# A change to a kernel

A Trainium2 kernel in raw Bass. Each change is traced through the code before it is run; then its result is given, and at the end why.

## The inputs

From the reference program:

~~~python
D_MODEL = 1024
BATCH = 1
SEQ = 2048
DEPTH = 2
DEC_BATCH = 8
DEC_SEQ = 4
PAST_LEN = 2048
PAGE_SIZE = 128
A_HEADS = 8
A_KV_HEADS = 2
A_GROUP = A_HEADS // A_KV_HEADS
A_HEAD_DIM = 64
WINDOW = 128
A_ROT_DIM = A_HEAD_DIM // 4
ROPE_THETA_A = 500000.0
B_HEADS = 4
B_DK = 128
B_DV = 128
RET_CHUNK = 128
ROPE_THETA_B = 10000.0
EPS = 1e-6
A_WIDTH = A_HEADS * A_HEAD_DIM
A_KV_WIDTH = A_KV_HEADS * A_HEAD_DIM
B_QK_WIDTH = B_HEADS * B_DK
B_V_WIDTH = B_HEADS * B_DV
MIX_WIDTH = A_WIDTH + B_V_WIDTH
SPLITS = (A_WIDTH, A_KV_WIDTH, A_KV_WIDTH, A_WIDTH, B_QK_WIDTH, B_QK_WIDTH, B_V_WIDTH, B_V_WIDTH)
IN_WIDTH = A_WIDTH + 2 * A_KV_WIDTH + A_WIDTH + 2 * B_QK_WIDTH + 2 * B_V_WIDTH
kernel_name = 'hymba_swa_sink_retention_step'
_drawn_inputs = setup_inputs
def setup_inputs(seed: int = 0) -> dict:
    key = jax.random.key(seed)
    ks = jax.random.split(key, 11)
    w_buf = min(WINDOW, PAST_LEN)
    f32 = jnp.float32
    return {
        'x_prompt': jax.random.normal(ks[0], (BATCH, SEQ, D_MODEL), f32),
        'x_sample': jax.random.normal(ks[1], (DEC_BATCH, DEC_SEQ, D_MODEL), f32),
        'cache_swa_k': jax.random.normal(ks[2], (DEPTH, DEC_BATCH, w_buf, A_KV_HEADS, A_HEAD_DIM), f32),
        'cache_swa_v': jax.random.normal(ks[3], (DEPTH, DEC_BATCH, w_buf, A_KV_HEADS, A_HEAD_DIM), f32),
        'state_ret': 0.5 * jax.random.normal(ks[4], (DEPTH, DEC_BATCH, B_HEADS, B_DK, B_DV), f32),
        'w_in': jax.random.normal(ks[5], (DEPTH, D_MODEL, IN_WIDTH), f32) * (D_MODEL ** -0.5),
        'w_out': jax.random.normal(ks[6], (DEPTH, MIX_WIDTH, D_MODEL), f32) * (MIX_WIDTH ** -0.5),
        'norm_g': 1.0 + 0.02 * jax.random.normal(ks[7], (DEPTH, D_MODEL), f32),
        'q_norm_g': 1.0 + 0.02 * jax.random.normal(ks[8], (DEPTH, A_HEAD_DIM), f32),
        'k_norm_g': 1.0 + 0.02 * jax.random.normal(ks[9], (DEPTH, A_HEAD_DIM), f32),
        'sinks': 0.5 * jax.random.normal(ks[10], (DEPTH, A_HEADS), f32),
    }
def setup_inputs(seed=0):
    import zlib
    import numpy as np
    out = dict(_drawn_inputs(seed))
    spreads = {}
    factors = {'q_norm_g': 8.0, 'sinks': 47.389}
    for name, (base, spread) in spreads.items():
        noise = np.random.default_rng([zlib.crc32(name.encode()), seed]).standard_normal(out[name].shape)
        drawn = base * np.exp(spread * noise) if base else spread * noise
        out[name] = jnp.asarray(drawn.astype(out[name].dtype))
    for name, factor in factors.items():
        out[name] = (out[name] * factor).astype(out[name].dtype)
    return out
~~~

## The kernel

This version passes the check below. Parts that the changes do not touch are left out, as marked.

~~~python
import concourse.bass as bass
from concourse import mybir
from contextlib import ExitStack
F32 = mybir.dt.float32
F16 = mybir.dt.float16
BF16 = mybir.dt.bfloat16
I32 = mybir.dt.int32
U16 = mybir.dt.uint16
ALU = mybir.AluOpType
ACT = mybir.ActivationFunctionType
AX = mybir.AxisListType
D_MODEL, SEQ, DEPTH, DEC_BATCH, DEC_SEQ, PAST = 1024, 2048, 2, 8, 4, 2048
A_HEADS, A_KV, A_DIM, WINDOW = 8, 2, 64, 128
A_GROUP = A_HEADS // A_KV
ROT = A_DIM // 4
B_HEADS, DK, DV = 4, 128, 128
EPS = 1e-6
P = 128
KT = D_MODEL // P
TILES = SEQ // P
STEPS = TILES + 1
NS = DEC_BATCH * DEC_SEQ
ROWS = SEQ + NS
# ... lines 24 to 27 left out
N_B = 4 * 2 * DK
N_O = D_MODEL
SHIFT = 512
H_SCALE = 2.0 ** 10
# ... lines 32 to 56 left out
def constants():
# ... lines 58 to 62 left out
    for name, theta, half in (("a", 500000.0, ROT // 2), ("b", 10000.0, DK // 2)):
# ... lines 64 to 86 left out
    cols = np.zeros((P, 32))
# ... lines 88 to 90 left out
    for h in range(B_HEADS):
# ... lines 92 to 97 left out
        for o, x in ((12, qs * qs / DV), (16, qs), (20, ks)):
            cols[:, o + h] = np.tile(x, P // NS)
# ... lines 100 to 103 left out
class Step:
    def __init__(self, c, i=0, at=0):
        self.v, self.half, self.par = c + 2 * i, c // 2 + i, c % 2
        self.fixed = isinstance(i, int)
        self.sample = self.fixed and c == at
        self.first = self.fixed and c == (1 if at == 0 else 0)
        self.rows = NS if self.sample else P
        self.tile = self.v - 1 if not self.fixed or c > at else c
        self.col = SEQ if self.sample else self.tile * P
        self.c, self.i, self.at = c, i, at
    def __add__(self, d):
        return Step(self.c + d, self.i, self.at)
# ... lines 116 to 122 stand in the diff
    return Step(c, i, SAMPLE_AT)
class Chain:
    def __init__(self, eng, sem, links, times):
        self.eng, self.sem, self.links, self.base, self.n = eng, sem, links, times * links, 0
    def __call__(self, ins):
        self.n += 1
        ins.then_inc(self.sem, 1)
# ... lines 130 to 139 stand in the diff
    with ExitStack() as ctx:
        def sb(name, shape, dt=F32):
            return ctx.enter_context(nc.sbuf_tensor(name, shape, dt))
        def sem(name):
            return ctx.enter_context(nc.semaphore(name))
        hT = sb("hT", [P, 2, KT, ROWS], F16)
        w_a = sb("w_a", [P, SHIFT + KT * N_A])
        w_b = sb("w_b", [P, SHIFT + KT * N_B])
        land = sb("land", [P, 2, 2 * A_W + 2 * KV_W])
        mix = sb("mix", [P, 2, A_W])
        r1 = sb("r1", [P, 4096])
        r2 = sb("r2", [P, 4384])
# ... lines 152 to 155 left out
        t_cols, eye = sb("t_cols", [P, 32]), sb("eye", [P, P])
# ... lines 157 to 167 left out
        cs = {k: sb(f"cs_{k}", [P, 8]) for k in ("A", "B0", "B1", "O")}
        ss, rs, rt = sb("ss", [P, 10]), sb("rs", [P, 2, 10]), sb("rt", [P, 10])
# ... lines 170 to 176 stand in the diff
        knew = r1[:, 3072:3072 + 2 * NS].rearrange("p (g n) -> p g n", g=2)
        stS = r1[:, 0:2048].rearrange("p (h b v) -> p h b v", h=2, b=DEC_BATCH)
# ... lines 179 to 182 left out
        xt_ = r1[:, 2048:4096].rearrange("p (b n) -> p b n", b=2)
# ... lines 184 to 193 left out
        osq = r2[:, 640:896]
        state = r2[:, 896:1152]
# ... lines 196 to 204 stand in the diff
        xh = land[:, 1, 0:1024].bitcast(F16).rearrange("p (e n) -> p e n", e=2)
        xjunk = land[:, 0, 0:1024]
        PA, PB, TK, S0, S1, X0, X1, OB = (
            ctx.enter_context(nc.psum_tensor(n, [P, 512], F32))
# ... lines 209 to 215 stand in the diff
        w_max, w_all, w_sc, qk_ld = sem("w_max"), sem("w_allreduced"), sem("w_scales"), sem("qk_gains_loaded")
        w_hi, w_lo = sem("w_hi"), sem("w_lo")
        a_qk, a_tk, a_te = sem("a_qk_ready"), sem("a_transposed"), sem("a_transposes_out")
        s_ct, s_ce = sem("cached_keys_transposed"), sem("cached_keys_out")
        qk_hi, qk_lo = sem("qk_hi"), sem("qk_lo")
        a_s, a_sm, a_ex = sem("a_scores"), sem("a_masked"), sem("a_probs")
        a_pt, a_po, a_pv, a_mx = sem("a_probsT"), sem("a_probsT_out"), sem("a_pv"), sem("a_mixed")
        a_pl = sem("a_probsT_lo")
        b_qk, b_tk, b_te = sem("b_qk_ready"), sem("b_transposed"), sem("b_transposes_out")
        b_st, b_dm, b_o = sem("b_scoresT"), sem("b_decayed"), sem("b_out")
        b_su, b_sq, b_mx, b_vb = sem("b_state"), sem("b_squares"), sem("b_mixed"), sem("b_vbd")
        mix_out = (sem("mix_out0"), sem("mix_out1"))
        kv_out, st_out, sts_out = sem("kv_out"), sem("state_out"), sem("sample_state_out")
        kvs_out, kc_out = sem("kv_sample_out"), sem("cache_shift_out")
        ckv_ld, sts_ld = sem("cache_loaded"), sem("sample_state_loaded")
        mx_ld, x_ld = (sem("mixed_loaded0"), sem("mixed_loaded1")), (sem("x_loaded0"), sem("x_loaded1"))
        y_out = (sem("y_out0"), sem("y_out1"))
# ... lines 233 to 240 stand in the diff
        ch_ams, ch_bo, ch_om = sem("chain_a_mix_sample"), sem("chain_b_out"), sem("chain_o_scale")
        ch_ou, ch_p, ch_h = sem("chain_o_unscale"), sem("chain_prologue"), sem("chain_h")
        ch_l, ch_asp = sem("chain_layer"), sem("chain_a_softmax_prompt")
        ch_g, ch_v, ch_sr = sem("chain_gains"), sem("chain_v"), sem("chain_sample_rope")
# ... lines 245 to 253 left out
            return (L * 2 + hb(ph)) * STEPS + s.v
        def hn(L, s):
# ... lines 256 to 265 stand in the diff
            return mT[s.par if s.fixed and s.c < SAMPLE_AT else 1 - s.par]
        def mh_of(s):
# ... lines 268 to 275 stand in the diff
            return (s.par + 1) % 2 if ph == "B0" else s.par
        def mix_count(ph, L, s):
            p = lpar(ph, s)
            return L * MIX_OUT[p] + MIX_OUT0[ph][p] + s.half + 1
        def piece(ph, L, s, p):
            if s.sample:
                return L * PIECES + PIECE0[ph] + 2 * s.at
            n = 3 if ph == "A" else 2
            if s.fixed and s.c < s.at:
                return L * PIECES + PIECE0[ph] + s.c * n + p
            return L * PIECES + PIECE0[ph] + 1 - n + s.v * n + p
# ... lines 287 to 293 left out
            return PP[PIECE0[ph] % 2][j * NS:(j + 1) * NS, :]
        def apiece(ph, L, s, p):
# ... lines 296 to 301 stand in the diff
            return SLOT[kind][:, :].bitcast(F16)[:, run(o, n)]
        def raw(kind, k, c=None):
# ... lines 304 to 306 left out
        def wparts(L, kind, k=KT, c=0):
            before = sum(W_CHUNKS[b] for b in BLOCKS[:BLOCKS.index(kind)])
            return L * sum(W_CHUNKS.values()) + before + k * len(CH[kind]) + c
        def hcols(s):
            return slice(s.col, s.col + s.rows) if s.fixed else bass.ds(s.col, P)
        def alone(eng, semaphore, value):
            eng.wait_ge(semaphore, value)
            eng.sem_inc(alone_count, 1)
        win = w_in.rearrange("l (k p) n -> l p k n", p=P)
        wout = w_out.rearrange("l (k p) n -> l p k n", p=P)
        def load_weights(eng, kind, layer):
            def cols(k, c0, n):
# ... lines 319 to 339 left out
        def _(pe):
            def proj(ph, L, s, p, k0, k1):
# ... lines 342 to 344 left out
                if k0 == 0:
                    pe.wait_ge(dve_piece, j)
# ... lines 347 to 353 stand in the diff
                            lhs = mT_of(s)[:, part * KT + k, 0:s.rows]
                        else:
# ... lines 356 to 362 left out
            def proj_sample(ph, L):
                s = Step(0) if ph == "A" else mid(SAMPLE_AT)
                j0 = piece(ph, L, s, 0)
                pe.wait_ge(dve_piece, j0 + 1 if ph == "A" else j0)
# ... lines 367 to 373 stand in the diff
                        if ph == "A":
                            cols = [w16(ph, k, c, wpart) for c in range(3)]
                        else:
                            cols = [w16(ph, k, c, wpart)[:, o:o + 256] for c in range(2) for o in (0, 256)]
# ... lines 378 to 489 left out
            def b_OS(ph, L, s):
# ... lines 491 to 512 left out
                for h in range(2):
# ... lines 514 to 518 left out
                    else:
# ... lines 520 to 535 stand in the diff
                        proj(ph, L, s, p, half * KT // 2, (half + 1) * KT // 2)
                        for work in f[2 * p + half]:
# ... lines 538 to 576 left out
            def b_work(ph, L, s):
# ... lines 578 to 594 stand in the diff
                a_step(L, Step(2), a_work(L, Step(2)))
                with pe.Fori(0, (STEPS - 3) // 2) as i:
# ... lines 597 to 632 left out
                pe.wait_ge(w_lo, wparts(L, "O"))
                step2("O", L, T0, [[lambda: b_ST("B1", L, F)], [lambda: b_OS("B1", L, F)], [], []])
                step2("O", L, T1, none)
                proj_sample("O", L)
# ... lines 637 to 643 stand in the diff
        def _(v):
            V = nc.vector
            def rsqrt(ch, x, y, t):
                ch(V.tensor_scalar(y.bitcast(I32), x.bitcast(I32), 1, None, ALU.logical_shift_right))
                V.tensor_scalar(x, x, -0.5, None, ALU.mult)
                ch(V.tensor_scalar(y.bitcast(I32), y.bitcast(I32), -1.0, MAGIC, ALU.mult, ALU.add))
                for _ in range(NEWTON):
                    ch(V.tensor_tensor(t, y, y, ALU.mult))
                    ch(V.tensor_tensor(t, t, x, ALU.mult))
                    ch(V.scalar_tensor_tensor(out=y, in0=t, scalar=1.5, in1=y, op0=ALU.add, op1=ALU.mult))
# ... lines 654 to 660 left out
            def w_absmax(L, kind, k):
                v.wait_ge(w_ld[k // 4], 64 * (wn(L, kind) + 3 + 2 * L))
                last = V.tensor_reduce(w_mx[:, k:k + 1], raw(kind, k), AX.X, ALU.max, apply_absolute_value=True)
                if k == KT - 1:
                    last.then_inc(ch_wm, 1)
            def w_top(L, kind):
                n = 2 * wn(L, kind)
                v.wait_ge(ch_wm, n + 1)
                V.tensor_tensor(w_mx[:, :], w_mx[:, :], ones[:, :] if kind == "O" else g_cur[:, :],
                                ALU.mult).then_inc(ch_wm, 1)
                v.wait_ge(ch_wm, n + 2)
                V.tensor_reduce(w_m1[:, :], w_mx[:, :], AX.X, ALU.max,
                                apply_absolute_value=True).then_inc(w_max, 1)
            def w_low(L, kind, k, c):
                v.wait_ge(w_hi, wparts(L, kind, k, c) + 1)
                V.scalar_tensor_tensor(out=w16(kind, k, c, 1), in0=raw(kind, k, c), scalar=w_gs[:, run(k, 1)],
                                       in1=w16(kind, k, c, 0), op0=ALU.mult, op1=ALU.subtract).then_inc(w_lo, 1)
            def w_scale(L, kind):
                ch = Chain(v, ch_ws, 4, wn(L, kind))
                v.wait_ge(w_all, wn(L, kind) + 1)
                ch(V.tensor_scalar(w_q[:, :], w_am[:, :], TOP, TINY, ALU.mult, ALU.max))
                ch(V.reciprocal(w_s[:, :], w_q[:, :]))
                V.tensor_scalar(w_gs[:, :], ones[:, :] if kind == "O" else g_cur[:, :], w_s[:, 0:1], None,
                                ALU.mult).then_inc(w_sc, 1)
                c = cs[kind]
                ch(V.tensor_scalar(c[:, 0:1], w_q[:, :], 1.0 if kind == "O" else 1.0 / H_SCALE, None, ALU.mult))
                if kind == "A":
                    V.tensor_scalar(c[:, 2:3], w_s[:, :], H_SCALE * V_DOWN, None, ALU.mult)
                    V.tensor_scalar(c[:, 3:4], c[:, 0:1], c[:, 0:1], 0.5 / (V_DOWN * P_TOP), ALU.mult, ALU.mult)
                if kind[0] == "B":
                    h = 2 * hb(kind)
                    V.tensor_scalar(c[:, 2:4], t_cols[:, 8 + h:10 + h], c[:, 0:1], None, ALU.mult)
                    V.tensor_scalar(c[:, 4:6], t_cols[:, 20 + h:22 + h], c[:, 0:1], None, ALU.mult)
                V.tensor_scalar(c[:, 1:2], c[:, 0:1], 0.5, None, ALU.mult).then_inc(ch_ws, 1)
                ch.end(1)
                alone(v, ch_ws, (wn(L, kind) + 1) * ch.links)
            def w_gain(layer):
                src = g_all[:, layer, :] if isinstance(layer, int) else \
                    g_all[:, bass.ds(layer, 1), :].rearrange("p o k -> p (o k)")
                return V.tensor_copy(g_cur[:, :], src)
# ... lines 701 to 708 stand in the diff
                last = V.scalar_tensor_tensor(out=q, in0=src, scalar=cs["A"][0:r, 0:1], in1=g, op0=ALU.mult,
                                              op1=ALU.mult)
                if not s.sample:
                    last.then_inc(dve_piece, 1)
# ... lines 713 to 722 left out
                last = V.scalar_tensor_tensor(out=k, in0=src, scalar=cs["A"][0:r, 0:1], in1=g, op0=ALU.mult,
                                              op1=ALU.mult)
# ... lines 725 to 732 left out
            def a_rotate(L, s, ch):
# ... lines 734 to 739 left out
                n, half = A_HEADS + A_KV, ROT // 2
# ... lines 741 to 945 left out
                ch(V.tensor_scalar(mdd[0:r, b:b + 1], mqq[0:r, b:b + 1], cs["O"][0:r, 0:1], None, ALU.mult))
                ch.end()
            def o_mlo(L, s):
                r, b, m = s.rows, s.par, mh_of(s)
                v.wait_ge(o_hi, L * STEPS + s.v + 1)
                V.scalar_tensor_tensor(out=m[0:r, 1, :], in0=mxt[0:r, b, :], scalar=minv[0:r, b:b + 1],
# ... lines 952 to 967 stand in the diff
                if p == 0:
                    v.wait_ge(x_ld[b], 16 * (L * (9 - b) + s.half + 1))
                if s.sample:
                    for j in range(2 * p, 2 * p + 2):
                        x = xt_[0:r, b, j * 256:(j + 1) * 256]
                        last = V.scalar_tensor_tensor(out=x, in0=quarter("O", j)[:, 0:256], scalar=mdd[0:r, b:b + 1],
                                                      in1=x, op0=ALU.mult, op1=ALU.add)
                    if p == 1:
                        last.then_inc(dve_piece, 1)
                    return
                x = xt_[0:r, b, p * 512:(p + 1) * 512]
                V.scalar_tensor_tensor(out=x, in0=bank("O", s, p)[0:r, :], scalar=mdd[0:r, b:b + 1], in1=x,
                                       op0=ALU.mult, op1=ALU.add).then_inc(dve_piece, 1)
            def h_rstd(L, s):
                r, b = s.rows, s.par
                ch = Chain(v, ch_h, 1 + RSQRT1_LINKS, L * STEPS + s.v)
                v.wait_ge(h_sq, hn(L, s) + 1)
                ch(V.tensor_scalar(xms[0:r, 0:1], xss[0:r, 0:1], 1.0 / D_MODEL, EPS, ALU.mult, ALU.add))
                y = xy[0:r, b:b + 1]
# ... lines 987 to 1001 stand in the diff
            V.memset(r2[:, :], 0.0).then_inc(init, 1)
            v.wait_ge(init, 1)
            v.wait_ge(id_ld, ID_LOADS * 16)
            V.memset(kT_hi[:, :, :], 0.0)
# ... lines 1006 to 1031 stand in the diff
                by_batch = sk_all[:, bass.ds(L, 1), :].rearrange("p o (g b h) -> p (o b) g h", g=A_KV, h=2)
                V.tensor_copy(sk[:, :].rearrange("p (b g h) -> p b g h", g=A_KV, h=2), by_batch)
# ... lines 1034 to 1214 left out
                o_step(F)
                o_add(L, F, 1)
# ... lines 1217 to 1223 stand in the diff
        def _(act):
            A = nc.scalar
            def w_high(L, kind, k, c):
                act.wait_ge(w_sc, wn(L, kind) + 1)
                done = wparts(L, kind, k, c)
                if not isinstance(done, int) or done > 0:
                    act.wait_ge(w_lo, done)
                A.activation(w16(kind, k, c, 0), raw(kind, k, c), ACT.Copy,
                             scale=w_gs[:, run(k, 1)]).then_inc(w_hi, 1)
            def a_q(L, s):
                r = s.rows
                act.wait_ge(pe_piece, piece("A", L, s, 0) + 1)
                if s.first:
                    act.wait_ge(a_qk, L * STEPS + 1)
                A.activation(sq[0:r, 0:A_W], bank("A", s, 0)[0:r, :], ACT.Square,
                             scale=cs["A"][0:r, 0:1]).then_inc(act_piece, 1)
# ... lines 1240 to 1247 stand in the diff
                src = quarter("A", 1) if s.sample else bank("A", s, 1)
                if s.sample:
                    c = c[NS:2 * NS, :]
                A.activation(sq[0:r, A_W:A_W + KV_W], src[0:r, 0:KV_W], ACT.Square, scale=c[0:r, 0:1])
                A.activation(land[0:r, b, A_W + KV_W:A_W + 2 * KV_W], src[0:r, KV_W:2 * KV_W], ACT.Copy,
                             scale=c[0:r, 0:1]).then_inc(act_piece, 1)
            def a_tanh(L, s):
                r = s.rows
                act.wait_ge(pe_piece, piece("A", L, s, 2) + 1)
                src, c = (quarter("A", 2), cs["A"][2 * NS:3 * NS, :]) if s.sample else (bank("A", s, 2), cs["A"])
                A.activation(land[0:r, s.par, A_W + 2 * KV_W:], src[0:r, :], ACT.Tanh,
                             scale=c[0:r, 1:2]).then_inc(act_piece, 1)
# ... lines 1260 to 1301 left out
            def b_vg(ph, L, s):
# ... lines 1303 to 1306 left out
                if s.sample:
# ... lines 1308 to 1312 left out
                    A.activation(land[0:r, b, 768:1024], quarter(ph, 3)[:, 0:256], ACT.Tanh,
                                 scale=c[q3, 1:2]).then_inc(act_piece, 1)
# ... lines 1315 to 1317 left out
                for h in range(2):
                    A.activation(vd[0:r, b, h * P:(h + 1) * P], src[0:r, h * P:(h + 1) * P], ACT.Copy,
                                 scale=c[0:r, 2 + h:3 + h])
                A.activation(land[0:r, b, 768:1024], src[0:r, 256:512], ACT.Tanh,
                             scale=c[0:r, 1:2]).then_inc(act_piece, 1)
# ... lines 1323 to 1333 left out
            def b_squares(ph, L, s):
                r = s.rows
                act.wait_ge(b_o, bn(ph, L, s) + 1)
                for h in range(2):
                    last = A.activation(osq[0:r, h * P:(h + 1) * P], OB[0:r, h * P:(h + 1) * P], ACT.Square,
                                        accum_out=oss[0:r, h:h + 1])
                last.then_inc(b_sq, 1)
            def o_mhi(L, s):
# ... lines 1342 to 1345 left out
                elif not (s.fixed and s.c == 0):
                    act.wait_ge(o_tm[b], mt_count(L, s))
# ... lines 1348 to 1397 stand in the diff
                    late = old and not (s - 2).sample
                    if old and not late:
# ... lines 1400 to 1499 left out
                    o_step(mid(CVO + k), None if last else k)
                o_step(F)
# ... lines 1502 to 1508 stand in the diff
        def _(pool):
            G = nc.gpsimd
            def share_max(L, kind):
                alone(pool, w_max, wn(L, kind) + 1)
                G.partition_all_reduce(w_am[:, :], w_m1[:, :], P, bass.bass_isa.ReduceOp.max).then_inc(w_all, 1)
# ... lines 1514 to 1518 left out
            def layer(L, last):
# ... lines 1520 to 1528 stand in the diff
        def _(sp):
            def xs(s, prompt, sample):
                return sample if s.sample else (
                    prompt[s.col:s.col + P, :] if s.fixed else prompt[bass.ds(s.col, P), :])
            def load_x(L, s, prompt, sample):
                sp.dma_start(xt_[0:s.rows, s.par, :], xs(s, prompt, sample)).then_inc(x_ld[s.par], 16)
# ... lines 1535 to 1545 left out
            def load_mixed(L, s):
# ... lines 1547 to 1553 left out
                sp.dma_start(mxt[0:s.rows, p, :], mixed[mixed_rows(s), :]).then_inc(mx_ld[p], 16)
            def load_states(ph, L):
                for h in range(2):
                    src = state_ret[bass.ds(L, 1), :, 2 * hb(ph) + h, :, :].rearrange("o b k v -> k (o b) v")
# ... lines 1558 to 1565 stand in the diff
                    sp.dma_start(qk_g[:, c, :], src[one, :].broadcast_to([P, A_DIM])).then_inc(qk_ld, 16)
            sp.dma_start(eye[:, :], ident).then_inc(id_ld, 16)
# ... lines 1568 to 1580 stand in the diff
            for l in range(DEPTH):
                loads.append((sk_all[:, l, :], sinks[l:l + 1, :].broadcast_to([P, A_HEADS])))
                for h in range(A_HEADS):
                    g, q = h // A_GROUP, h % A_GROUP
                    loads.append((sks_all[q * NS:(q + 1) * NS, l, g:g + 1],
                                  sinks[l:l + 1, h:h + 1].broadcast_to([NS, 1])))
# ... lines 1587 to 1608 stand in the diff
                    return x[bass.ds(L, 1)]
# ... lines 1610 to 1621 left out
                for o, c0 in ((nk_p, A_W), (nv_p, A_W + KV_W)):
                    sp.dma_start(at(o).rearrange("o n w g d -> (o n w) (g d)"),
                                 land[:, E.par, c0:c0 + KV_W]).then_inc(kv_out, 16)
# ... lines 1625 to 1628 left out
                def mixed_T(s):
# ... lines 1630 to 1634 left out
                    alone(sp, o_lo, L * STEPS + s.v + 1)
# ... lines 1636 to 1644 stand in the diff
                    for h in range(2):
                        sp.wait_ge(b_su, bn(ph, L, S) + 1)
                        dst = at(nst_s)[:, :, 2 * hb(ph) + h, :, :].rearrange("o b k v -> k (o b) v")
                        sp.dma_start(dst, stS[:, h, :, :]).then_inc(sts_out, 16)
# ... lines 1649 to 1700 left out
                    o_step(mid(c))
# ... lines 1702 to 1708 stand in the diff
            sp.wait_ge(kvs_out, DEPTH * 256)
            sp.wait_ge(st_out, 64 + DEPTH * 64)
            sp.wait_ge(sts_out, DEPTH * 64)
            sp.wait_ge(kv_out, DEPTH * 32)
            for p in range(2):
                sp.wait_ge(y_out[p], 16 * DEPTH * (9 - p))
                sp.wait_ge(mix_out[p], 16 + 16 * DEPTH * MIX_OUT[p])
# ... lines 1716 to 1742 left out
~~~

## The check

Each version is built for the chip and then run in the instruction-level simulator with its race detector on. The run must end, and the outputs must be finite and agree with the reference within bounds. A version can fail by a data race, a semaphore race, a deadlock, NaN or inf, wrong values, a read of memory that it has not written, or a refusal by the build. The simulator fills memory that was never written with NaN and refuses most reads of bytes that still belong to an earlier tile.

## Change 1, to the kernel above

~~~diff
--- before.py
+++ after.py
@@ -116,7 +116,8 @@
     def __sub__(self, d):
         return Step(self.c - d, self.i, self.at)
 SAMPLE_AT = 2
-PRO_K = ((0, 1), (2, 3), (4, 5), (6,), (7,))
+RING = 6
+GROUPS = ((0, 1), (1, 2), (3, 4), (7, 4), (11, 4), (15, 2))
 CV0 = 7
 CVO = 8
 def mid(c, i=0):
@@ -130,10 +131,6 @@
         self.eng.wait_ge(self.sem, self.base + self.n)
     def end(self, unwaited=0):
         assert self.n + unwaited == self.links, (self.n, self.links)
-def early(c, i=0):
-    s = Step(c, 2 * i)
-    s.ring, s.turn = c % 4, c // 4 + i
-    return s
 def trunk(nc, x_prompt, x_sample, cache_k, cache_v, state_ret, w_in, w_out, norm_g, q_g, k_g, sinks,
           rope_ap, rope_as, rope_bp, rope_bs, mask_a, mask_s, decay, decay_s, cols, ident,
           y_p, y_s, nk_p, nv_p, nst_p, nk_s, nv_s, nst_s, mixed):
@@ -170,7 +167,8 @@
         mr, nm, sd, es, rsum, rr = (sb(n, [P, 2, A_GROUP]) for n in ("mr", "nm", "sd", "es", "rsum", "rr"))
         oss, oms, oy, ot = (sb(n, [P, 2]) for n in ("oss", "oms", "oy", "ot"))
         mq, mqq, minv, mdd = sb("mq", [P, 1]), sb("mqq", [P, 2]), sb("minv", [P, 2]), sb("mdd", [P, 2])
-        xss, xms, xy, xt = (sb(n, [P, m]) for n, m in (("xss", 2), ("xms", 2), ("xy", 4), ("xt", 2)))
+        pss, pms, py, pt = (sb(n, [P, 8]) for n in ("pss", "pms", "py", "pt"))
+        xss, xms, xy, xt = (sb(n, [P, m]) for n, m in (("xss", 2), ("xms", 2), ("xy", 2), ("xt", 2)))
         ck = r1[:, 0:1024].rearrange("p (b c) -> p b c", c=KV_W)
         cv = r1[:, 1024:2048].rearrange("p (b c) -> p b c", c=KV_W)
         kts = r1[:, 2048:3072]
@@ -196,9 +194,9 @@
         stm = r2[:, 1152:1408]
         vbd = r2[:, 2176:2176 + 2048].rearrange("p (h b v) -> p h b v", h=2, b=DEC_BATCH)
         xn = r2[:, 288:1312]
-        x4 = r1[:, 0:4096].rearrange("p (q n) -> p q n", q=4)
-        xn2 = r2[:, 3360:4384]
-        xsq = r2[:, 1824:2848]
+        px = w_b[:, 0:RING * 1024].rearrange("p (q n) -> p q n", q=RING)
+        ph = w_b[:, RING * 1024:(RING + 2) * 1024].bitcast(F16).rearrange("p (b e n) -> p b e n", b=2, e=2)
+        pjunk = w_b[:, (RING + 2) * 1024:].bitcast(BF16)
         mT = tuple(r2[:, o:o + 1024].bitcast(F16).rearrange("p (e n) -> p e n", e=2 * KT) for o in (2336, 1312))
         mTs = r2[:, 0:256].bitcast(F16).rearrange("p (e n) -> p e n", e=2 * KT)
         mh = tuple(r2[:, o:o + 1024].bitcast(F16).rearrange("p (e n) -> p e n", e=2) for o in (3360, 288))
@@ -209,7 +207,7 @@
             for n in ("PA", "PB", "TK", "S0", "S1", "X0", "X1", "OB"))
         PP, SS, XX = (PA, PB), (S0, S1), (X0, X1)
         id_ld, c_ld, xy_cp = sem("identity_gains_loaded"), sem("tables_loaded"), sem("x_copied")
-        x4_ld = tuple(sem(f"prologue_x_loaded{q}") for q in range(4))
+        px_ld = tuple(sem(f"prologue_x_loaded{q}") for q in range(RING))
         init = sem("memsets_done")
         pe_piece, act_piece, dve_piece = sem("pe_piece"), sem("act_piece"), sem("dve_piece")
         w_ld = (sem("w_loaded_lo"), sem("w_loaded_hi"))
@@ -233,8 +231,8 @@
         o_sc, o_hi, o_lo = (sem(n) for n in ("o_scale", "o_hi", "o_lo"))
         o_tm = (sem("mixedT_landed0"), sem("mixedT_landed1"))
         x_hi, x_lo = sem("x_hi"), sem("x_lo")
-        h_sq, h_rs, h_xn, h_t, h_hi, h_lo = (sem(n) for n in (
-            "h_squares", "h_rstd", "h_normed", "h_transposed", "h_hi", "h_lo"))
+        h_sq, h_rs = sem("h_squares"), sem("h_rstd")
+        h_in = (sem("h_landed0"), sem("h_landed1"))
         alone_count = sem("alone_count")
         ch_wm, ch_ws = sem("chain_w_max"), sem("chain_w_scale")
         ch_an, ch_asm, ch_amx = sem("chain_a_norm"), sem("chain_a_softmax"), sem("chain_a_mix")
@@ -256,10 +254,6 @@
             return (L + 1) * STEPS + s.v
         def tn(L, s):
             return L * TILES + s.v - 1
-        def pro(L):
-            return isinstance(L, int) and L < 0
-        def h_banks(s):
-            return XX if s.par else (TK, S0)
         def mT_of(s):
             if s.sample:
                 return mTs
@@ -268,8 +262,11 @@
             return mh[0 if s.fixed and s.c < SAMPLE_AT else s.par]
         def mt_count(L, s):
             return 16 * (L * (9 - s.par) + s.half)
-        def xn_of(s):
-            return xn if s.par else xn2
+        def h_count(L, s):
+            return 16 * ((L + 1) * (9 - s.par) + s.half + 1)
+        def all_h(eng, L):
+            for p in range(2):
+                eng.wait_ge(h_in[p], 16 * (L + 2) * (9 - p))
         def wn(L, kind):
             return L * 4 + BLOCKS.index(kind)
         def lpar(ph, s):
@@ -296,6 +293,9 @@
             return L * APIECES + APIECE0[ph] + (s.v * 3 + p if ph == "A" else s.v)
         def run(o, n):
             return slice(o, o + n) if isinstance(o, int) else bass.ds(o, n)
+        def p_col(n):
+            j = max(j for j in range(len(GROUPS)) if GROUPS[j][0] <= n)
+            return 4 - 4 * (j % 2) + n - GROUPS[j][0]
         def w16(kind, k, c, part):
             c0, n = CH[kind][c]
             o = (k * WIDTH[kind] + c0) * 2 + part * n
@@ -347,7 +347,9 @@
                     if ph == "O" and p == 0:
                         pe.wait_ge(o_tm[s.par], mt_count(L, s) + 16)
                     if ph == "A" and p == 0:
-                        pe.wait_ge(h_lo, 16 * (L * STEPS + s.v + 1))
+                        if s.first:
+                            pe.wait_ge(h_in[0], h_count(L - 1, Step(0)))
+                        pe.wait_ge(h_in[s.par], h_count(L - 1, s))
                 for k in range(k0, k1):
                     for part, wpart in ((0, 0), (0, 1), (1, 0)):
                         if ph == "O":
@@ -367,7 +369,7 @@
                 if ph == "O":
                     pe.wait_ge(o_tm[s.par], mt_count(L, s) + 16)
                 if ph == "A":
-                    pe.wait_ge(h_lo, 16 * (L * STEPS + SAMPLE_AT + 1))
+                    pe.wait_ge(h_in[0], h_count(L - 1, Step(0 if L == 0 else SAMPLE_AT)))
                 for k in range(KT):
                     for part, wpart in ((0, 0), (0, 1), (1, 0)):
                         lhs = mTs[:, part * KT + k, :] if ph == "O" else hT[:, part, k, SEQ:SEQ + NS]
@@ -520,16 +522,6 @@
                         last = nc.tensor.matmul(S1[:, h * P:(h + 1) * P], k, vd[:, b, h * P:(h + 1) * P],
                                                 start=True, stop=True)
                 last.then_inc(b_o, 1)
-            def tr8(src, banks, r):
-                for k in range(KT):
-                    last = nc.tensor.transpose(banks[k // 4][:, (k % 4) * P:(k % 4) * P + r],
-                                               src[0:r, k * P:(k + 1) * P], eye[0:r, 0:r])
-                return last
-            def h_T(s):
-                if not (s.fixed and s.c < 2):
-                    pe.wait_ge(h_lo, 16 * (s.v - 1))
-                alone(pe, h_xn, s.v + 1)
-                tr8(xn_of(s), h_banks(s), s.rows).then_inc(h_t, 1)
             def step2(ph, L, s, f):
                 for p in range(2):
                     for half in range(2):
@@ -578,17 +570,9 @@
                 return [[lambda: b_T(ph, L, s - 1)], [lambda: b_ST(ph, L, s - 1)],
                         [lambda: b_OS(ph, L, s - 1)], []]
             pe.wait_ge(id_ld, ID_LOADS * 16)
-            for c in range(2):
-                h_T(Step(c))
-            with pe.Fori(0, (STEPS - 3) // 2) as i:
-                h_T(Step(2, i))
-                h_T(Step(3, i))
-            h_T(Step(STEPS - 1))
             def layer(L, last):
                 E, F = Step(STEPS - 1), mid(STEPS - 1)
                 T0, T1, S, T2 = (mid(c) for c in range(4))
-                if not last:
-                    pe.wait_ge(h_lo, 16 * (L + 1) * STEPS)
                 pe.wait_ge(w_lo, wparts(L, "A"))
                 proj_sample("A", L)
                 a_step(L, Step(1), a_work(L, Step(1), False))
@@ -637,7 +621,7 @@
                 with pe.Fori(0, (STEPS - 3) // 2) as i:
                     for c in (3, 4):
                         step2("O", L, mid(c, i), none)
-            with pe.Fori(0, DEPTH - 1) as L:
+            for L in range(DEPTH - 1):
                 layer(L, False)
             layer(DEPTH - 1, True)
         @block.vector
@@ -701,8 +685,8 @@
             def a_land_q(L, s):
                 r, b = s.rows, s.par
                 v.wait_ge(act_piece, apiece("A", L, s, 0) + 1)
-                if s.first:
-                    v.wait_ge(h_lo, 16 * (L + 1) * STEPS)
+                if s.first and L > 0:
+                    all_h(v, L - 1)
                 q = land[0:r, b, 0:A_W].rearrange("p (h d) -> p h d", d=A_DIM)
                 src = bank("A", s, 0)[0:r, 0:A_W].rearrange("p (h d) -> p h d", d=A_DIM)
                 g = qk_g[0:r, 0, :].unsqueeze(1).broadcast_to([r, A_HEADS, A_DIM])
@@ -952,16 +936,9 @@
                                        in1=m[0:r, 0, :], op0=ALU.mult, op1=ALU.subtract).then_inc(o_lo, 1)
             def x_low(L, s):
                 r, b = s.rows, s.par
-                v.wait_ge(x_hi, L * STEPS + s.v + 1)
+                v.wait_ge(x_hi, hn(L, s) + 1)
                 V.scalar_tensor_tensor(out=xh[0:r, 1, :], in0=xt_[0:r, b, :], scalar=xy[0:r, b:b + 1],
                                        in1=xh[0:r, 0, :], op0=ALU.mult, op1=ALU.subtract).then_inc(x_lo, 1)
-            def h_lo_part(s):
-                for q, bk in enumerate(h_banks(s)):
-                    v.wait_ge(h_hi, 2 * s.v + q + 1)
-                    src = bk[:, :].rearrange("p (k t) -> p k t", t=P)[:, :, 0:s.rows]
-                    last = V.tensor_tensor(hT[:, 1, 4 * q:4 * q + 4, hcols(s)], src,
-                                           hT[:, 0, 4 * q:4 * q + 4, hcols(s)], ALU.subtract)
-                last.then_inc(h_lo, 16)
             def o_add(L, s, p):
                 r, b = s.rows, s.par
                 v.wait_ge(pe_piece, piece("O", L, s, p) + 1)
@@ -987,15 +964,22 @@
                 rsqrt1(ch, xms[0:r, 0:1], y, xt[0:r, 0:1])
                 V.tensor_scalar(y, y, H_SCALE, None, ALU.mult).then_inc(h_rs, 1)
                 ch.end()
-            def h_rstd_pair(j):
-                r, cols = (NS, slice(0, 1)) if j == 0 else (P, slice(0, 2))
+            def p_rstd(j):
+                n, g = GROUPS[j]
+                r, cols = (NS if n == 0 else P), slice(4 - 4 * (j % 2), 4 - 4 * (j % 2) + g)
                 ch = Chain(v, ch_p, 1 + RSQRT_LINKS, j)
-                v.wait_ge(h_sq, 2 * j + 1)
-                ch(V.tensor_scalar(xms[0:r, cols], xss[0:r, cols], 1.0 / D_MODEL, EPS, ALU.mult, ALU.add))
-                y = xy[0:r, 2 * (j % 2) + cols.start:2 * (j % 2) + cols.stop]
-                rsqrt(ch, xms[0:r, cols], y, xt[0:r, cols])
-                V.tensor_scalar(y, y, H_SCALE, None, ALU.mult).then_inc(h_rs, 1 if j == 0 else 2)
+                v.wait_ge(h_sq, n + g)
+                if j > 1:
+                    v.wait_ge(x_lo, GROUPS[j - 1][0])
+                ch(V.tensor_scalar(pms[0:r, cols], pss[0:r, cols], 1.0 / D_MODEL, EPS, ALU.mult, ALU.add))
+                rsqrt(ch, pms[0:r, cols], py[0:r, cols], pt[0:r, cols])
+                V.tensor_scalar(py[0:r, cols], py[0:r, cols], H_SCALE, None, ALU.mult).then_inc(h_rs, g)
                 ch.end()
+            def p_low(n):
+                r, c = (NS if n == 0 else P), p_col(n)
+                v.wait_ge(x_hi, n + 1)
+                V.scalar_tensor_tensor(out=ph[0:r, n % 2, 1, :], in0=px[0:r, n % RING, :], scalar=py[0:r, c:c + 1],
+                                       in1=ph[0:r, n % 2, 0, :], op0=ALU.mult, op1=ALU.subtract).then_inc(x_lo, 1)
             E = Step(STEPS - 1)
             v.sem_inc(dve_piece, 1)
             V.memset(ones[:, :], 1.0)
@@ -1006,26 +990,40 @@
             V.memset(kT_lo[:, :, :], 0.0)
             w_gain(0).then_inc(ch_l, 1)
             v.wait_ge(ch_l, 1)
-            PAIRS = TILES // 2
-            h_rstd_pair(0)
-            h_rstd_pair(1)
-            for j in range(1, PAIRS + 1):
-                if j < PAIRS:
-                    h_rstd_pair(j + 1)
-                if j == 3:
-                    w_scale(0, "A")
-                h_lo_part(Step(2 * j - 2))
-                h_lo_part(Step(2 * j - 1))
-                if j in (1, 2):
-                    for q in range(4 * j - 4, 4 * j):
-                        w_absmax(0, "A", q)
-                if j == 2:
-                    w_top(0, "A")
-                if j > 3:
-                    for q in PRO_K[j - 4]:
-                        for c in range(3):
-                            w_low(0, "A", q, c)
-            h_lo_part(E)
+            p_rstd(0)
+            p_rstd(1)
+            p_low(0)
+            for q in range(4):
+                w_absmax(0, "A", q)
+            p_low(1)
+            p_low(2)
+            p_rstd(2)
+            for q in range(4, KT):
+                w_absmax(0, "A", q)
+            w_top(0, "A")
+            p_low(3)
+            p_low(4)
+            w_scale(0, "A")
+            for q in range(KT):
+                w_low(0, "A", q, 0)
+                if q in (0, 2, 3):
+                    p_low({0: 5, 2: 7, 3: 9}[q])
+                if q == 4:
+                    p_rstd(4)
+                if q == 6:
+                    p_low(14)
+                w_low(0, "A", q, 1)
+                if q == 5:
+                    p_low(12)
+                w_low(0, "A", q, 2)
+                if q in (0, 2, 3, 4, 5):
+                    p_low({0: 6, 2: 8, 3: 10, 4: 11, 5: 13}[q])
+                if q == 1:
+                    p_rstd(3)
+                if q == 6:
+                    p_rstd(5)
+            p_low(15)
+            p_low(16)
             v.wait_ge(c_ld, CONST_LOADS * 16)
             def layer(L, last):
                 v.wait_ge(qk_ld, 32 * (L + 1))
@@ -1217,7 +1215,7 @@
                 if not last:
                     h_rstd(L, F)
                     x_low(L, F)
-            with v.Fori(0, DEPTH - 1) as L:
+            for L in range(DEPTH - 1):
                 layer(L, False)
             layer(DEPTH - 1, True)
         @block.scalar
@@ -1240,8 +1238,8 @@
             def a_kv(L, s):
                 r, b, c = s.rows, s.par, cs["A"]
                 act.wait_ge(pe_piece, piece("A", L, s, 1) + 1)
-                if s.first:
-                    act.wait_ge(h_lo, 16 * (L + 1) * STEPS)
+                if s.first and L > 0:
+                    all_h(act, L - 1)
                 if s.fixed and s.c == 2:
                     act.wait_ge(kvs_out, (L + 1) * 256)
                     act.wait_ge(a_pv, 2 * L * STEPS + 2)
@@ -1348,50 +1346,63 @@
                 A.activation(mh_of(s)[0:r, 0, :], mxt[0:r, b, :], ACT.Copy, scale=minv[0:r, b:b + 1]).then_inc(o_hi, 1)
             def h_squares(L, s):
                 r = s.rows
-                if pro(L):
-                    act.wait_ge(x4_ld[s.ring], 16 * (s.turn + 1))
-                    x, out, col = x4[0:r, s.ring, :], xsq, 0 if s.par or s.sample else 1
-                    if not s.sample:
-                        act.wait_ge(h_sq, s.v)
-                else:
-                    act.wait_ge(dve_piece, piece("O", L, s, 1) + 2)
-                    x, out, col = xt_[0:r, s.par, :], xjunk, 0
-                A.activation(out[0:r, :], x, ACT.Square, accum_out=xss[0:r, col:col + 1]).then_inc(h_sq, 1)
-            def h_norm(s):
-                r, x, col = s.rows, x4[0:s.rows, s.ring, :], 0 if s.sample else (2, 3, 0, 1)[(s.c - 1) % 4]
-                if not (s.fixed and s.c < 2):
-                    act.wait_ge(h_t, s.v - 1)
-                act.wait_ge(h_rs, s.v + 1)
-                A.activation(xn_of(s)[0:r, :], x, ACT.Copy, scale=xy[0:r, col:col + 1]).then_inc(h_xn, 1)
-            def h_hi_part(s):
-                act.wait_ge(h_t, s.v + 1)
-                for q, bk in enumerate(h_banks(s)):
-                    src = bk[:, :].rearrange("p (k t) -> p k t", t=P)[:, :, 0:s.rows]
-                    A.activation(hT[:, 0, 4 * q:4 * q + 4, hcols(s)], src, ACT.Copy).then_inc(h_hi, 1)
+                act.wait_ge(dve_piece, piece("O", L, s, 1) + 2)
+                A.activation(xjunk[0:r, :], xt_[0:r, s.par, :], ACT.Square,
+                             accum_out=xss[0:r, 0:1]).then_inc(h_sq, 1)
+            def p_squares(n):
+                r, c, j = (NS if n == 0 else P), p_col(n), [g for g, _ in GROUPS].index(n) if (
+                    n in [g for g, _ in GROUPS]) else 0
+                act.wait_ge(px_ld[n % RING], 16 * (n // RING + 1))
+                if j > 1:
+                    act.wait_ge(h_rs, GROUPS[j - 1][0])
+                A.activation(pjunk[0:r, :], px[0:r, n % RING, :], ACT.Square,
+                             accum_out=pss[0:r, c:c + 1]).then_inc(h_sq, 1)
+            def p_high(n):
+                r, c = (NS if n == 0 else P), p_col(n)
+                act.wait_ge(h_rs, n + 1)
+                if n > 1:
+                    act.wait_ge(h_in[n % 2], 16 * (n // 2))
+                A.activation(ph[0:r, n % 2, 0, :], px[0:r, n % RING, :], ACT.Copy,
+                             scale=py[0:r, c:c + 1]).then_inc(x_hi, 1)
             def x_high(L, s):
                 r, b = s.rows, s.par
                 act.wait_ge(h_rs, hn(L, s) + 1)
-                act.wait_ge(h_lo, 16 * hn(L, s))
+                if not (s.fixed and s.c == 0):
+                    act.wait_ge(h_in[1 - s.par], h_count(L, s - 1))
                 A.activation(xh[0:r, 0, :], xt_[0:r, b, :], ACT.Copy, scale=xy[0:r, b:b + 1]).then_inc(x_hi, 1)
             E = Step(STEPS - 1)
             act.wait_ge(init, 1)
-            h_squares(-1, early(0))
-            h_norm(early(0))
-            h_squares(-1, early(1))
-            h_squares(-1, early(2))
-            for j in range(1, TILES // 2 + 1):
-                h_norm(early(2 * j - 1))
-                if j < TILES // 2:
-                    h_squares(-1, early(2 * j + 1))
-                    h_squares(-1, early(2 * j + 2))
-                h_hi_part(early(2 * j - 2))
-                h_norm(early(2 * j))
-                h_hi_part(early(2 * j - 1))
-                if j > 3:
-                    for q in PRO_K[j - 4]:
-                        for c in range(3):
-                            w_high(0, "A", q, c)
-            h_hi_part(E)
+            for n in range(3):
+                p_squares(n)
+            p_high(0)
+            p_squares(3)
+            p_high(1)
+            p_squares(4)
+            p_high(2)
+            p_squares(5)
+            p_squares(6)
+            p_high(3)
+            p_high(4)
+            for q in range(KT):
+                if q in (0, 4):
+                    p_squares({0: 7, 4: 13}[q])
+                if q in (2, 3, 5, 6):
+                    p_high({2: 7, 3: 9, 5: 12, 6: 14}[q])
+                w_high(0, "A", q, 0)
+                if q in (1, 4):
+                    p_squares({1: 9, 4: 14}[q])
+                if q in (0, 2, 3, 5):
+                    p_high({0: 5, 2: 8, 3: 10, 5: 13}[q])
+                if q == 6:
+                    p_squares(16)
+                w_high(0, "A", q, 1)
+                if q in (0, 1, 2, 3, 5):
+                    p_squares({0: 8, 1: 10, 2: 11, 3: 12, 5: 15}[q])
+                w_high(0, "A", q, 2)
+                if q in (0, 4):
+                    p_high({0: 6, 4: 11}[q])
+            p_high(15)
+            p_high(16)
             def layer(L, last):
                 def a_step(s, k=None):
                     tail, old = not s.sample, not (s.fixed and s.c < 2)
@@ -1502,7 +1513,7 @@
                 if not last:
                     h_squares(L, F)
                     x_high(L, F)
-            with act.Fori(0, DEPTH - 1) as L:
+            for L in range(DEPTH - 1):
                 layer(L, False)
             layer(DEPTH - 1, True)
         @block.gpsimd
@@ -1520,9 +1531,11 @@
                 for kind, after in (("B0", "A"), ("B1", "B0"), ("O", "B1"), ("A", "O"))[:3 if last else 4]:
                     nl = L + 1 if kind == "A" else L
                     pool.wait_ge(dve_piece, L * PIECES + PIECE0[after] + (3 if kind == 'A' else 1))
+                    if kind == "B0" and L == 0:
+                        all_h(pool, -1)
                     load_weights(G, kind, nl)
                     share_max(nl, kind)
-            with pool.Fori(0, DEPTH - 1) as L:
+            for L in range(DEPTH - 1):
                 layer(L, False)
             layer(DEPTH - 1, True)
         @block.sync
@@ -1558,8 +1571,18 @@
                     sp.dma_start(stS[:, h, :, :], src).then_inc(sts_ld, 16)
             xp, ys = x_prompt[0], y_p[0]
             xsm, ysm = x_sample.rearrange("b t d -> (b t) d"), y_s.rearrange("b t d -> (b t) d")
-            def load_early(s):
-                sp.dma_start(x4[0:s.rows, s.ring, :], xs(s, xp, xsm)).then_inc(x4_ld[s.ring], 16)
+            def load_px(n):
+                s = Step(n)
+                sp.dma_start(px[0:s.rows, n % RING, :], xs(s, xp, xsm)).then_inc(px_ld[n % RING], 16)
+            def p_T(n):
+                s = Step(n)
+                sp.wait_ge(x_lo, n + 1)
+                sp.dma_start_transpose(hT[:, :, :, hcols(s)].rearrange("p e k t -> p (e k) t"),
+                                       ph[0:s.rows, n % 2, :, :].rearrange("p e n -> p (e n)")
+                                       ).then_inc(h_in[n % 2], 16)
+            def load_caches(L):
+                for dst, src in ((ck, cache_k), (cv, cache_v)):
+                    sp.dma_start(dst, src[bass.ds(L, 1)].rearrange("o b w g d -> w (o b) (g d)")).then_inc(ckv_ld, 16)
             def load_gains(layer):
                 one = slice(layer, layer + 1) if isinstance(layer, int) else bass.ds(layer, 1)
                 for c, src in enumerate((q_g, k_g)):
@@ -1568,13 +1591,8 @@
             with nc.allow_non_contiguous_dma(reason="small gains"):
                 for l in range(DEPTH):
                     sp.dma_start(g_all[:, l, :], norm_g[l].rearrange("(k p) -> p k", p=P)).then_inc(id_ld, 16)
-            for c in range(4):
-                load_early(early(c))
-            def next_early(s):
-                sp.wait_ge(h_xn, s.v - 3)
-                load_early(s)
-            for c in range(4, 8):
-                next_early(early(c))
+            for n in range(RING):
+                load_px(n)
             loads = [(t_cols[:, :], cols), (t_rap[:, :, :, :], rope_ap), (t_ras[:, :, :], rope_as),
                      (t_rbp[:, :, :, :], rope_bp), (t_rbs[:, :, :], rope_bs), (t_ma[:, :, :], mask_a),
                      (t_ms[:, :], mask_s), (t_dec[:, :, :], decay), (t_decs[:, :, :], decay_s)]
@@ -1587,22 +1605,20 @@
             assert len(loads) == CONST_LOADS
             with nc.allow_non_contiguous_dma(reason="small gains and sinks"):
                 load_gains(0)
-                each = -(-len(loads) // (STEPS - 8))
-                for c in range(8, STEPS):
-                    next_early(early(c))
-                    for dst, src in loads[(c - 8) * each:(c - 7) * each]:
+                each = -(-len(loads) // (STEPS - 6))
+                for n in range(STEPS):
+                    p_T(n)
+                    if n + RING < STEPS:
+                        load_px(n + RING)
+                    for dst, src in loads[max(n - 5, 0) * each:max(n - 4, 0) * each]:
                         sp.dma_start(dst, src).then_inc(c_ld, 16)
+            load_caches(0)
             sp.dma_start(ys, xp).then_inc(xy_cp, 16)
             sp.dma_start(ysm, xsm).then_inc(xy_cp, 16)
             for o, i in ((nk_s, cache_k), (nv_s, cache_v)):
                 for l in range(DEPTH):
                     sp.dma_start(o[l, :, 0:WINDOW - DEC_SEQ].rearrange("b w g d -> b (w g d)"),
                                  i[l, :, DEC_SEQ:WINDOW].rearrange("b w g d -> b (w g d)")).then_inc(kc_out, 16)
-            def load_caches(L):
-                for dst, src in ((ck, cache_k), (cv, cache_v)):
-                    sp.dma_start(dst, src[bass.ds(L, 1)].rearrange("o b w g d -> w (o b) (g d)")).then_inc(ckv_ld, 16)
-            sp.wait_ge(h_lo, 16 * STEPS)
-            load_caches(0)
             E = Step(STEPS - 1)
             def layer(L, last):
                 def at(x):
@@ -1636,9 +1652,10 @@
                     sp.dma_start_transpose(mT_of(s), mh_of(s)[0:s.rows, :, :].rearrange("p e n -> p (e n)")
                                            ).then_inc(o_tm[s.par], 16)
                 def h_T(s):
-                    alone(sp, x_lo, L * STEPS + s.v + 1)
+                    alone(sp, x_lo, hn(L, s) + 1)
                     sp.dma_start_transpose(hT[:, :, :, hcols(s)].rearrange("p e k t -> p (e k) t"),
-                                           xh[0:s.rows, :, :].rearrange("p e n -> p (e n)")).then_inc(h_lo, 16)
+                                           xh[0:s.rows, :, :].rearrange("p e n -> p (e n)")
+                                           ).then_inc(h_in[s.par], 16)
                 for ph in ("B0", "B1"):
                     store_mix(ph, L, T0)
                     store_mix(ph, L, T1)
@@ -1702,7 +1719,7 @@
                 store_y(F)
                 alone(sp, y_out[0], 16 * (L + 1) * 9)
                 alone(sp, y_out[1], 16 * (L + 1) * 8)
-            with sp.Fori(0, DEPTH - 1) as L:
+            for L in range(DEPTH - 1):
                 layer(L, False)
             layer(DEPTH - 1, True)
             sp.wait_ge(kc_out, 2 * DEPTH * 16)
~~~

### Trace

1. The diff, in order.
   - `RING`, `GROUPS` replace `PRO_K`; `early` goes.
   - `pss, pms, py, pt` are [P, 8]; `xy` shrinks to 2.
   - `px`, `ph`, `pjunk` lie in `w_b`; `x4`, `xn2`, `xsq` go.
   - `px_ld[6]` replaces `x4_ld`; `h_in[2]` replaces `h_lo`; `h_xn`, `h_t`, `h_hi` go.
   - `h_count`, `all_h`, `p_col` are new.
   - PE: waits on `h_in`; prologue transposes go.
   - DVE: `p_rstd`, `p_low`, a new interleave with weight work.
   - ACT: `p_squares`, `p_high`, a new interleave; `x_high` waits on `h_in`.
   - Pool: `all_h(pool, -1)` before the first B0 load.
   - SP: `load_px`, `p_T`, an earlier `load_caches(0)`; `h_T` increments `h_in`.
   - Layer loops become Python loops.

2. Layout. `w_b` has 512 + 8*1024 = 8704 words. `px` takes 0:6144, `ph` 6144:8192 (4096 fp16 = 2*2*1024), and `pjunk` the last 512 words, 1024 bf16. The views are disjoint and exactly sized. The new scratch adds about 120 bytes per partition.

3. Groups: 1+2+4+4+4+2 = 17 steps. `p_col` gives column 4; 0,1; 4..7; 0..3; 4..7; 0,1. The slice in `p_rstd` uses the same base, 4 - 4*(j%2). The increments of `h_rs` sum to 17, which matches `hn(L, s)` = (L+1)*17 + v, as do 17 each for `h_sq`, `x_hi` and `x_lo`. `x_low` and SP's `h_T` moved to `hn`, which adds the 17 prologue counts.

4. Are the small columns overwritten too soon? `p_squares(7)` (j=3) reuses columns 0..3, last held by group 1; it waits `h_rs` >= 3, the end of group 1. n=11 waits 7, n=15 waits 11. `p_rstd(2)` overwrites `py` column 4 after `x_lo` >= 1; `p_rstd(3)` waits 3, `p_rstd(4)` 7, `p_rstd(5)` 11. `x_lo` follows `x_hi`, so both readers of `py` have finished. Closed.

5. Ring slots. `load_px(n + RING)` follows `p_T(n)`, whose `sp.wait_ge(x_lo, n + 1)` covers square, high and low reads of slot n%6. For n=6, `px_ld[0]` must reach 32; for n=16, `px_ld[4]` must reach 48. Two loads of one semaphore never overlap. The Trainium skill's DMA page warns that shared semaphores mix partial counts; `h_in[n % 2]` is safe too, since `p_high(n)` waits 16*(n//2) before `x_lo` can allow transpose n. That wait also frees `ph[n % 2]`: n=2 waits 16, n=16 waits 128.

6. Does the interleave deadlock? First trips: ACT squares 0,1,2; DVE `p_rstd(0)`, `p_rstd(1)` need 1 and 3. `p_high(0)`, `p_low(0)`, `p_T(0)` follow, which gives `h_in[0]`=16 for `p_high(2)` and load 6 for `p_squares(6)`. `p_rstd(2)` needs `h_sq` 7, reached before `p_high(3)`.
   Middle: at q=1 ACT does squares 9 and 10, so `p_rstd(3)` sees 11 and `p_high(7)` gets `h_rs` >= 8. At q=3 `p_high(10)` needs `h_in[0]` 80, from `p_T(8)`; `p_low(8)` ended q=2. At q=4 squares 13,14 give 15 for `p_rstd(4)`, before `p_high(11)`. At q=5 `p_high(13)` needs `p_T(11)`, and `p_low(11)` closed q=4.
   Last: square 16 at q=6 needs load 16 after `p_T(10)`; `p_rstd(5)` sees 17; `p_high(15)` needs `p_T(13)`; `p_high(16)` needs `p_T(14)`. Highs and lows run 0..16 ascending on both engines, and `w_high` never needs a `w_low` queued behind an unmet wait.

7. `h_in` in the layers. The sequence has 9 even and 8 odd steps. `all_h(eng, L-1)` waits 16*(L+1)*(9-p), equal to `h_count(L-1, .)` at the last steps. Layer 1's Step(1) uses tile 0, produced at mid(0), parity 0; the `s.first` wait on `h_in[0]` for Step(0) covers it. Step(2) uses tile 1, produced at mid(1), already awaited by Step(1)'s `h_in[1]` wait. The sample lies at mid(2), which `Step(0 if L == 0 else SAMPLE_AT)` selects. From Step(3) the two orders coincide. Right.

8. `xh` reuse: `x_high` waits `h_in[1 - s.par]` for s-1, the preceding transpose. At c=0 in layer 0 no earlier transpose used `xh`. `land` is untouched by the new prologue, so omitting the layer 0 waits in `a_land_q` and `a_kv` exposes nothing there.

9. `w_b` handover: the first B0 load waits 144 and 128 on `h_in`, so every `px` and `ph` read and every `pjunk` write precedes it. `load_caches(0)` fills `r1`, which no printed prologue line now uses. `r2` is still zeroed before `init`.

10. Values and transpose. `ph` part 0 is fp16(x*py), part 1 is x*py minus part 0. `p_T` puts column e*1024 + k*128 + p at partition p, the form used in the layers. Rows 32 and 128 are multiples of 16, dtype is 2 bytes, the destination is SBUF and the issuer is SP. All transposes printed are on SP, so one stream. The constant loads take 3 per step from n=5 to 16: 36 places for the 9 + 18 printed entries.

11. Does the removed `act.wait_ge(h_sq, s.v)` matter? Squares 0,1,2 now write `pjunk` with no wait between them. Nothing ever reads `pjunk`, the accumulator columns differ, and the Trainium skill's TensorE and PSUM pages give ScalarE a strict FIFO. Its warning about one engine concerns read-after-write, which is absent here. Both writers are one in-order engine, so the last bytes are immaterial. Whether the detector objects to such a pair is the residual risk; the former wait suggests caution.

12. Python scope: `ph` is shadowed by parameters and by a loop in SP's nested `layer`, but `p_T`, `p_low` and `p_high` sit outside them. Lines left out could hold other bindings; none is printed.

13. No certain fault was met. The riskiest new access is the back-to-back write of `pjunk`, closed by ACT's queue order and the lack of any reader; next is the `w_b` reuse, closed by `all_h(pool, -1)`. The forecast is a pass, with a race report as the main alternative.

Verdict before the run: it passes the check (chance of passing: 70 in 100).

### Result

The version failed with a data race.

~~~text
RaceCondition: Single-core race (core 0)
WRITE(w_b) without proper synchronization with prior op WRITE(w_b) which is Activation instruction #1, but this WRITE is only synchronized with Activation instructions through #0.
Prior Instruction I-13922 : ACT Activation wait:S[prologue_x_loaded0]>=16 out=[dt.bfloat16@w_b_set+16384:[[17408, 32], [1, 1024]], dt.float32@pss_set+4:[[8, 32], [1, 1]]] in=[dt.float32@w_b_set:[[8704, 32], [1, 1024]], 0, 1, 0] func=ActivationFunctionType.Square  update:S[h_squares]++1
Current Instruction I-13924 : ACT Activation wait:S[prologue_x_loaded1]>=16 out=[dt.bfloat16@w_b_set+16384:[[17408, 128], [1, 1024]], dt.float32@pss_set:[[8, 128], [1, 1]]] in=[dt.float32@w_b_set+1024:[[8704, 128], [1, 1024]], 0, 1, 0] func=ActivationFunctionType.Square  update:S[h_squares]++1
~~~

## Trying a fix

Step 11 names this pair and wrongly lets queue order excuse it. I-13922 is `p_squares(1)` (column 4, 32 rows is `p_squares(0)`), I-13924 its successor; both write `pjunk`, at `w_b` bf16 offset 16384, without completion ordering. Restoring `h_sq` >= n orders all 17 squares.

~~~diff
--- before.py
+++ after.py
@@ -1354,4 +1354,6 @@
                     n in [g for g, _ in GROUPS]) else 0
                 act.wait_ge(px_ld[n % RING], 16 * (n // RING + 1))
+                if n > 0:
+                    act.wait_ge(h_sq, n)
                 if j > 1:
                     act.wait_ge(h_rs, GROUPS[j - 1][0])
~~~

Each square from n = 1 now waits until the n earlier squares have incremented `h_sq`, so no two writes of `pjunk` are unordered. Those increments come from earlier instructions in ACT's own queue, so the wait adds no cycle with DVE or SP. No count or space total changes. The remaining risk is a second fault, hidden so far in the `h_in` handovers, the weight interleave or left-out lines; the printed counts agree. Chance of passing: 77 in 100.

The patched version passed the check.

The run confirms that the waits on `h_sq` cure the race, and the check reports no second fault; the patched version was not run on a chip. The waits at n = 7, 11 and 15 were already implied through `h_rs` by an earlier `p_high`. The cause's "I-13922 is `p_squares(1)`" is false: it is `p_squares(0)`, and I-13924 is `p_squares(1)`.

## Why change 1 failed

The message decides it: the check wants two writes of the same SBUF bytes ordered by a wait or an explicit drain, even where one engine issues them in program order. Before the change `act.wait_ge(h_sq, s.v)` supplied it for `xsq`. A chip would likely not be harmed: the Trainium skill's TensorE page gives ScalarE a strict FIFO, no printed line reads `pjunk`, and the B0 load into `w_b` waits in `all_h(pool, -1)`.

The trace in hindsight. Step 11 went wrong. It found the pair, "Squares 0,1,2 now write `pjunk` with no wait between them", and closed it with "Both writers are one in-order engine, so the last bytes are immaterial". That answers whether a chip computes wrong values, while the check also runs a race detector. It named the detector's view as the residual risk and left it unresolved. Step 13 then called the access "closed by ACT's queue order and the lack of any reader", which is false for this check.

The deleted line `act.wait_ge(h_sq, s.v)` pointed to a failure before the run. It made ACT wait on its own previous square although each square's full output went to the junk buffer `xsq`, a wait with little purpose except to order those writes. Step 1 listed `p_squares` without the removal of this wait. Steps 6 and 9, on the interleave and the `w_b` handover, hold; the patched version passed with both unchanged.

To carry over. When a rewritten prologue drops an engine's wait on its own semaphore, look for a scratch output that consecutive instructions share. This race detector wants two writes of the same SBUF bytes ordered by waits, directly or by way of another engine, or by an explicit drain, even on one in-order engine and even if nobody reads them.
